# A change to a kernel

A Trainium2 kernel in raw Bass. Each change is traced through the code before it is run; then its result is given, and at the end why.

## The inputs

From the reference program:

~~~python
D_MODEL = 1024
BATCH = 1
SEQ = 1024
DEPTH = 1
DEC_BATCH = 8
DEC_SEQ = 16
PAST_LEN = 512
CHUNK = 64
RET_HEADS = 4
RET_DK = 128
RET_DV = 128
ROPE_BASE = 10000.0
ATT_HEADS = 4
ATT_HEAD_DIM = 128
IDX_HEADS = 8
IDX_DIM = 64
TOPK_MAX = 256
Q_BLOCK = 128
NUM_BUCKETS = 32
MAX_DISTANCE = 128
N_GROUPS = 4
EXPERTS_PER_GROUP = 8
N_EXPERTS = N_GROUPS * EXPERTS_PER_GROUP
TOP_E = 2
D_EXPERT = 256
ROW_BLOCK = 128
EPS = 1e-6
NEG_INF = -1e30
RET_WIDTH = RET_HEADS * RET_DV
ATT_WIDTH = ATT_HEADS * ATT_HEAD_DIM
MIX_WIDTH = RET_WIDTH + ATT_WIDTH
PROJ_SIZES = (RET_HEADS * RET_DK, RET_HEADS * RET_DK, RET_WIDTH, RET_WIDTH, ATT_WIDTH, ATT_WIDTH, ATT_WIDTH, IDX_HEADS * IDX_DIM, IDX_DIM, IDX_HEADS)
N_PROJ = 2 * RET_HEADS * RET_DK + 2 * RET_WIDTH + 3 * ATT_WIDTH + IDX_HEADS * IDX_DIM + IDX_DIM + IDX_HEADS
kernel_name = 'hybrid_retention_dsa_hmoe_stream'
_drawn_inputs = setup_inputs
def setup_inputs(seed: int = 0) -> dict:
    key = jax.random.key(seed)
    ks = jax.random.split(key, 20)
    f32 = jnp.float32
    def nrm(k, shape, scale):
        return jax.random.normal(k, shape, f32) * scale
    return {
        'x_prompt': nrm(ks[0], (BATCH, SEQ, D_MODEL), 1.0),
        'x_sample': nrm(ks[1], (DEC_BATCH, DEC_SEQ, D_MODEL), 1.0),
        'cache_attn_k': nrm(ks[2], (DEPTH, DEC_BATCH, PAST_LEN, ATT_HEADS, ATT_HEAD_DIM), 1.0),
        'cache_attn_v': nrm(ks[3], (DEPTH, DEC_BATCH, PAST_LEN, ATT_HEADS, ATT_HEAD_DIM), 1.0),
        'cache_idx_k': nrm(ks[4], (DEPTH, DEC_BATCH, PAST_LEN, IDX_DIM), 1.0),
        'state_ret': nrm(ks[5], (DEPTH, DEC_BATCH, RET_HEADS, RET_DK, RET_DV), 1.0),
        'rel_bias': nrm(ks[6], (NUM_BUCKETS, ATT_HEADS), 0.1),
        'g_mix': 1.0 + nrm(ks[7], (DEPTH, D_MODEL), 0.01),
        'w_in': nrm(ks[8], (DEPTH, D_MODEL, N_PROJ), D_MODEL ** -0.5),
        'g_ret': 1.0 + nrm(ks[9], (DEPTH, RET_WIDTH), 0.01),
        'w_out': nrm(ks[10], (DEPTH, MIX_WIDTH, D_MODEL), MIX_WIDTH ** -0.5),
        'g_ffn': 1.0 + nrm(ks[11], (DEPTH, D_MODEL), 0.01),
        'w_group': nrm(ks[12], (DEPTH, D_MODEL, N_GROUPS), D_MODEL ** -0.5),
        'b_group': nrm(ks[13], (DEPTH, N_GROUPS), 0.01),
        'w_expert_router': nrm(ks[14], (DEPTH, D_MODEL, N_GROUPS, EXPERTS_PER_GROUP), D_MODEL ** -0.5),
        'b_expert_router': nrm(ks[15], (DEPTH, N_GROUPS, EXPERTS_PER_GROUP), 0.01),
        'w_gate': nrm(ks[16], (DEPTH, N_EXPERTS, D_MODEL, D_EXPERT), D_MODEL ** -0.5),
        'w_up': nrm(ks[17], (DEPTH, N_EXPERTS, D_MODEL, D_EXPERT), D_MODEL ** -0.5),
        'w_down': nrm(ks[18], (DEPTH, N_EXPERTS, D_EXPERT, D_MODEL), D_EXPERT ** -0.5),
        'g_final': 1.0 + nrm(ks[19], (D_MODEL,), 0.01),
    }
def setup_inputs(seed=0):
    import zlib
    import numpy as np
    out = dict(_drawn_inputs(seed))
    spreads = {}
    factors = {'rel_bias': 4.443,
     'b_group': 5.485,
     'b_expert_router': 11.05,
     'g_final': 181.986,
     'g_ret': 4.652,
     'g_ffn': 2.695}
    for name, (base, spread) in spreads.items():
        noise = np.random.default_rng([zlib.crc32(name.encode()), seed]).standard_normal(out[name].shape)
        drawn = base * np.exp(spread * noise) if base else spread * noise
        out[name] = __import__('jax').numpy.asarray(drawn.astype(out[name].dtype))
    for name, factor in factors.items():
        out[name] = (out[name] * factor).astype(out[name].dtype)
    return out
~~~

## The kernel

This version passes the check below. Parts that the changes do not touch are left out, as marked.

~~~python
import math
from contextlib import ExitStack
import numpy as np
import concourse.bass as bass
from concourse import mybir
F32 = mybir.dt.float32
I32 = mybir.dt.int32
F32R = mybir.dt.float32r
ALU = mybir.AluOpType
ACT = mybir.ActivationFunctionType
AX = mybir.AxisListType.X
P = 128
D = 1024
KD = D // P
SEQ, NB, NS, PAST = 1024, 8, 16, 512
TP = SEQ // P
T = TP + 1
NTOK = T * P
RH = AH = 4
IH, ID = 8, 64
CHUNK = 64
TOPK_P, TOPK_S = 256, (PAST + NS) // 4
NG, EPG = 4, 8
NE = NG * EPG
DE = 256
CAP, ROWS = 96, 32
PARTS_OF = P // ROWS
NMAIN = NE * CAP // P
NOVER, TOGETHER = 24, 6
NBLK = NMAIN + NOVER
NSLOT = 5
# ... lines 32 to 37 left out
SCORES = [P * (b + 1) for b in range(FIRST_B, TP)] + [PAST + P]
NSC = len(SCORES)
WORDS = 53200
HEAD_W = 2 * P + 6
# ... lines 42 to 48 stand in the diff
    return TOPK_P if j < NSC - 1 else TOPK_S
def decays():
    return (1.0 - np.exp2(-5.0 - np.arange(RH))).astype(np.float64)
def slot_position(row):
    part, nth = row // ROWS, row % ROWS
# ... lines 54 to 58 left out
def const_table():
    i = np.arange(P)
    blk = (i[None, :] // NS) == (i[:, None] // NS)
    parts = {
# ... lines 63 to 67 left out
        "thr_sign": np.tile([SCORES[j] - 2 * topk(j) + 1.5 for j in BY_ACT], (P, 1)),
# ... lines 69 to 74 left out
        "blocks": np.tile(np.arange(NBLK), (P, 1)),
# ... lines 76 to 78 left out
    at, n = {}, 0
    for k, a in parts.items():
        at[k] = (n, n + a.shape[1])
        n += a.shape[1]
    return np.concatenate([a.astype(np.float32) for a in parts.values()], 1), at
def head_tables():
    i = np.arange(P)
    dif = i[None, :] - i[:, None]
    blk = (i[None, :] // NS) == (i[:, None] // NS)
    kd = P ** -0.5
    return np.concatenate([np.concatenate([
        np.where(dif >= 0, kd * x ** -(i[:, None] + 1.0), 0),
        np.where((dif >= 0) & blk, kd * x ** -(i[:, None] % NS + 1.0), 0),
        np.stack([kd * x ** (P - 1.0 - i), kd * x ** (NS - 1.0 - i % NS), x ** (i + 1.0), x ** (i % NS + 1.0),
                  np.full(P, x ** P), np.full(P, x ** NS)], 1)], 1) for x in decays()], 1).astype(np.float32)
def rotary_tables():
# ... lines 95 to 98 left out
    cos, sin = np.cos(ang), np.concatenate([-np.sin(ang), np.sin(ang)], 1)
    return [np.ascontiguousarray(a.reshape(T, P, -1).transpose(1, 0, 2)).astype(np.float32) for a in (cos, sin)]
def bucket_onehot():
    rel = np.arange(-255, 128)
    nb = BUCKETS // 2
    exact = nb // 2
    n = np.abs(rel)
    nf = np.maximum(n, 1).astype(np.float32)
    far = exact + (np.log(nf / np.float32(exact)) / np.float32(math.log(MAXDIST / exact)) * np.float32(nb - exact)).astype(np.int32)
    b = np.where(rel > 0, nb, 0) + np.where(n < exact, n, np.minimum(far, nb - 1))
    return np.pad((b[None, :] == np.arange(BUCKETS)[:, None]).astype(np.float32), ((0, 0), (0, 1)))
CONST, CAT = const_table()
# ... lines 111 to 117 stand in the diff
        arena_at = -(-nc.sbuf_base // 32) * 32
        ctx.enter_context(nc.sbuf_tensor("arena", [P, WORDS], F32))
        psum = ctx.enter_context(nc.psum_tensor("psum", [P, 8 * 512], F32))
        def bank(n, start=0, width=512):
            return psum[:, 512 * n + start:512 * n + start + width]
        def sem(name):
            return ctx.enter_context(nc.semaphore(name))
        top, places = [0], []
        def place(at, words, pattern=None, dtype=F32, **kw):
            places.append(at)
            a = nc.alloc_sbuf_tensor_at(f"place{len(places)}", [P, words], dtype, offset=arena_at + 4 * at, align_bytes=4)[:, :]
            return a.rearrange(pattern, **kw) if pattern else a
        def take(words, pattern=None, **kw):
            top[0] += words
            return place(top[0] - words, words, pattern, **kw)
        def take_rounded(words, pattern=None, **kw):
            return take(words, pattern, dtype=F32R, **kw)
# ... lines 135 to 138 left out
        def C(name):
            start, end = CAT[name]
            return cst[:, start:end] if start < LATE else cst_late[:, start - LATE:end - LATE]
        ident = C("ident")
# ... lines 143 to 151 left out
        mark_h = top[0] = -(-top[0] // 8) * 8
# ... lines 153 to 155 left out
        mark = top[0]
        hT_hi = take_rounded(KD * NTOK, "p (k n) -> p k n", k=KD)
        mark_hi = top[0]
        top[0] = mark_mix
# ... lines 160 to 162 left out
        relu = [take(D)]
# ... lines 164 to 172 left out
        top[0] = mark_hi
# ... lines 174 to 184 left out
        top[0] = mark_hi + 2 * KD * 512
# ... lines 186 to 188 left out
        onehot = take(384)
# ... lines 190 to 199 left out
        top[0] = mark_mix + 4 * NTOK + KD * 512
        qkT = [take(2 * P) for _ in range(2)]
        assert top[0] <= mark
        top[0] = mark_hi
        w_hi, w_lo = (take_rounded(KD * 512, "p (k n) -> p k n", k=KD) for _ in range(2))
        rot_cos = take(T * P // 2, "p (t c) -> p t c", t=T)
        rot_sin = take(T * P, "p (t c) -> p t c", t=T)
# ... lines 207 to 224 left out
        top[0] = mark_hi
# ... lines 226 to 251 left out
        top[0] = mark
        w_out_hi = take_rounded(8 * D, "p (c n) -> p c n", c=8)
        e_try, picked = (take(T * NE, "p (t n) -> p t n", t=T) for _ in range(2))
        assert top[0] <= mark_hi
# ... lines 256 to 263 stand in the diff
        top[0] = mark_hi
# ... lines 265 to 270 stand in the diff
        h2 = [take(D) for _ in range(2)]
        h2T = [take(D, "p (k n) -> p k n", k=KD) for _ in range(2)]
        mix_hi = [take_rounded(D, "p (c n) -> p c n", c=8) for _ in range(2)]
# ... lines 274 to 288 left out
        e_cnt, e_blk, e_incl, e_base = (take(NE) for _ in range(4))
        hot, weighed = (take(2 * T * NE, "p (j t n) -> p j t n", j=2, t=T) for _ in range(2))
# ... lines 291 to 296 stand in the diff
        def dn(at):
            return place(at, 2 * D, "p (k n) -> p k n", k=2)
        up_at = [LATE + 8 - LATE % 8] + [mark_h + 2 * KD * DE * n for n in range(3)] + [mark]
        dn_at = [mark + 2 * KD * DE, mark + 2 * KD * DE + 2 * D] + [mark_h + 6 * KD * DE + 2 * D * n for n in range(3)]
# ... lines 301 to 306 left out
        top[0] = mark_route
        x_rows = [take(D) for _ in range(2)]
# ... lines 309 to 326 stand in the diff
        w_idx_in, small_in, key_both = sem("w_idx_in"), sem("small_in"), sem("key_both")
        ssq_done, ms_done, rstd_done, h_done, tr_done, w_idx_hi = (sem(n) for n in ("ssq_done", "ms_done", "rstd_done", "h_done", "tr_done", "w_idx_hi"))
        proj1_done, proj1_read = sem("proj1_done"), sem("proj1_read")
        pool_set, route_scaled = sem("pool_set"), sem("route_scaled")
        w_idx_low, bias_vec_done, bias_out, bias_in = sem("w_idx_low"), sem("bias_vec_done"), sem("bias_out"), sem("bias_in")
        consts_late_in, both_cross, iq_zero_done = sem("consts_late_in"), sem("both_cross"), sem("iq_zero_done")
        idx_out = sem("idx_out")
# ... lines 334 to 361 left out
        expert_out = nc.dram_tensor("expert_out", (2 * NTOK, D), F32).ap()
        h2_dram = nc.dram_tensor("normed_frames", (NTOK, D), F32).ap()
# ... lines 364 to 384 left out
        QUERIES = [r for r in RESULTS if r[0] == "query"]
# ... lines 386 to 417 left out
        PARTS, CHOSEN = ((0, 4), (4, TP), (TP, T)), (1, 3, 4)
# ... lines 419 to 421 left out
        def stand(engine):
            engine.sem_inc(stood, 1)
# ... lines 424 to 441 left out
        exp_ready, exp_done, picks_done, rank_ps, slots_done = (sem(n) for n in ("exp_ready", "exp_done", "picks_done", "rank_ps", "slots_done"))
        rows_done = sem("rows_done")
        mix_hi_done, mix_lo_done, frames_ps, frames_done = (sem(n) for n in ("mix_hi_done", "mix_lo_done", "frames_ps", "frames_done"))
# ... lines 445 to 448 left out
        y_out = [sem(f"y_out{n}") for n in range(2)]
        xT_first, gu_ps, hid_done, hid_ps, hidT_done, dn_ps, y_act, y_dve = (sem(n) for n in (
# ... lines 451 to 460 stand in the diff
        y7_out = [sem(f"y7_out{n}") for n in range(3)]
        w_out_in, w_out_landed, route_in = [sem("w_out_in"), rot_in], (16, 32 + 32), sem("route_in")
        h2_out = [sem(f"h2_out{n}") for n in range(2)]
# ... lines 464 to 469 stand in the diff
            for t in range(3):
# ... lines 471 to 507 left out
            def load_head_tables(h):
                sp.dma_start(head_c[h % 2], i_["head_tables"][:, h * HEAD_W:(h + 1) * HEAD_W]).then_inc(head_in[h % 2], 16)
                sp.dma_start(head_g[h % 2], i_["g_ret"][0:1, h * P:(h + 1) * P].partition_broadcast(P).rearrange("p a n -> p (a n)")).then_inc(head_in[h % 2], 16)
# ... lines 511 to 513 left out
            sp.dma_start(s_old, i_["state_ret"][0, :, 0].rearrange("b k v -> k b v")).then_inc(s_old_in, 16)
            for h in range(RH):
                sp.wait_ge(w_lo_done, 4 * (h + 1))
                if h + 1 < RH:
# ... lines 518 to 523 stand in the diff
                sp.dma_start(o_["ret_s"][0, :, h].rearrange("b k v -> k b v"), s_old).then_inc(s_new_out, 16)
                sp.wait_ge(s_new_out, 16 * (h + 1))
                if h + 1 < RH:
                    sp.dma_start(s_old, i_["state_ret"][0, :, h + 1].rearrange("b k v -> k b v")).then_inc(s_old_in, 16)
# ... lines 528 to 628 left out
            load_down(4)
            for e in range(NSLOT, NE):
# ... lines 631 to 638 stand in the diff
                    for u in range(TOGETHER):
                        i = TOGETHER * r + u
                        e = sp.value_load(over_meta[0:1, bass.ds(i, 1)], min_val=0, max_val=NE - 1)
                        sp.wait_ge(dn_ps, i + NMAIN)
                        stand(sp)
                        w_g, w_u, w_d = (i_[n][0, bass.ds(e, 1)] for n in ("w_gate", "w_up", "w_down"))
# ... lines 645 to 656 stand in the diff
            pool.memset(iq_zero, 0.0).then_inc(pool_set, 1)
            pool.wait_ge(pool_set, 2)
            def move_low(u):
                _, n, c = QUERIES[u]
                tiles = query_tiles(n)
                low = iq_low[u % 2][:, 0:len(tiles), :]
                pool.wait_ge(low_done, low_count("query", n, c))
                pool.dma_start(iq_pair[64:128, tiles[0]:tiles[-1] + 1, 2 * c, :], low[0:64]).then_inc(pair_in[u % 2], 16)
# ... lines 665 to 681 left out
            pool.wait_ge(search_done, 1)
# ... lines 683 to 689 stand in the diff
                if n < STEPS:
# ... lines 691 to 693 left out
                    pool.tensor_tensor(qk_rot[b], qk_c[b], qk_s[b], ALU.add).then_inc(rot_done, 1)
# ... lines 695 to 722 left out
            def gather(e):
                if e >= 2:
                    pool.wait_ge(h2tr_ps, T + e - 1)
                pool.indirect_dma_start(x_rows[e % 2], None, h2_dram, bass.IndirectOffsetOnAxis(ap=block_frames[:, e:e + 1], axis=0),
                                        bounds_check=NTOK - 1, oob_is_err=False).then_inc(x6_in[e % 2], 16)
            def scatter(e):
                pool.wait_ge(y_act, e + 1)
                pool.wait_ge(y_dve, e + 1)
                pool.indirect_dma_start(expert_out, bass.IndirectOffsetOnAxis(ap=block_rows[:, e:e + 1], axis=0), y_rows[e % 2], None,
                                        bounds_check=2 * NTOK - 1, oob_is_err=False).then_inc(y_out[e % 2], 16)
# ... lines 733 to 744 stand in the diff
                    for u in range(TOGETHER):
# ... lines 746 to 769 stand in the diff
            act.dma_start(ident, i_["const"][:, 0:P]).then_inc(consts_in, 16)
            def squares(t):
                act.wait_ge(*x_in_landed(t))
                if t:
                    act.wait_ge(ssq_done, t)
                nc.scalar.activation(squared0, x_in[t], ACT.Square, accum_out=ssq[:, t:t + 1]).then_inc(ssq_done, 1)
# ... lines 776 to 781 left out
            def evicted(kind, n, c):
                g = result(kind, n, c)
                act.wait_ge(proj1_done, g + 1)
                at = 4 + g % 4
# ... lines 786 to 915 left out
            for step in range(STEPS + 3):
# ... lines 917 to 929 left out
                if searches:
                    act.wait_ge(pivot_done, rounds_before(step) + 1)
# ... lines 932 to 937 stand in the diff
                    output_rows(step - 2)
                if 1 <= step <= STEPS:
                    act.wait_ge(qkT_ps, step)
                    nc.scalar.copy(qkT[(step - 1) % 2], bank(6, 0, 2 * P)).then_inc(qkT_done, 1)
# ... lines 942 to 1045 left out
            def rows_first(b):
                act.wait_ge(h2tr_ps, T + b + 1)
                nc.scalar.copy(xT[b % 2][:, 0:KD // 2], bank(2).rearrange("p (k n) -> p k n", k=KD // 2)).then_inc(xT_first, 1)
            def gate_silu(b):
                act.wait_ge(gu_ps, b + 1)
                if b >= 2:
                    act.wait_ge(hid_done, b - 1)
                nc.scalar.activation(silu6[b % 2], bank(b % 2, 0, DE), ACT.Silu).then_inc(silu_done, 1)
            def rows_out(b):
# ... lines 1055 to 1061 stand in the diff
            act.wait_ge(h2_out[1], 16 * (T // 2))
            rows_first(0)
# ... lines 1064 to 1078 stand in the diff
                    for u in range(TOGETHER):
                        i = TOGETHER * r + u
                        act.wait_ge(h2tr_ps, i + T + NMAIN + 1)
                        nc.scalar.copy(xT[0], bank(2, 0, D).rearrange("p (k n) -> p k n", k=KD)).then_inc(h2T_done, 1)
# ... lines 1083 to 1106 stand in the diff
        def _(v):
            order = Order()
            def mean_square(t):
                v.wait_ge(ssq_done, t + 1)
                nc.vector.tensor_scalar(ssq[:, t:t + 1], ssq[:, t:t + 1], 1.0 / D, EPS, ALU.mult, ALU.add).then_inc(ms_done, 1)
# ... lines 1112 to 1124 left out
            def low(kind, n, c):
# ... lines 1126 to 1470 left out
                def each(a, width):
                    return a.unsqueeze(1).broadcast_to([P, n, width])
# ... lines 1473 to 1520 left out
                L(v, tt(hot_pe[:, :, tiles], C("blocks")[:, 0:NMAIN].unsqueeze(1).unsqueeze(1).broadcast_to([P, 2, n, NMAIN]),
                        slot_block[:, :, tiles].unsqueeze(3).broadcast_to([P, 2, n, NMAIN]), ALU.is_equal))
                L(v, nc.vector.scalar_tensor_tensor(row_value[:, :, tiles], rank[:, :, tiles], float(CAP + CAP * NE),
                                                    C("row").rearrange("p (j t) -> p j t", j=2)[:, :, tiles], ALU.is_lt, ALU.mult))
# ... lines 1525 to 1585 left out
            def hidden_turned(b):
                v.wait_ge(hid_ps, b + 1)
                nc.vector.tensor_copy(hidT[b % 2], bank(4, 0, DE).rearrange("p (k n) -> p k n", k=2)).then_inc(hidT_done, 1)
            def hidden(b):
# ... lines 1590 to 1592 left out
                nc.vector.tensor_tensor(hid[b % 2], bank(b % 2, DE, DE), silu6[b % 2], ALU.mult).then_inc(hid_done, 1)
            def rows_out(b):
# ... lines 1595 to 1601 stand in the diff
            normed(T - 1)
            ranks(2, *PARTS[2])
            main_frames(2)
            place_frames(slice(0, NMAIN), main_values).then_inc(frames_done, 1)
# ... lines 1606 to 1610 left out
            def over_slots():
# ... lines 1612 to 1621 left out
                L(v, nc.vector.scalar_tensor_tensor(beyond, rank, float(CAP + CAP * NE), beyond, ALU.is_ge, ALU.mult))
                L(v, tt(slots_f, slot, beyond, ALU.add))
# ... lines 1624 to 1633 stand in the diff
                L(v, ts(over_meta[:, 0:NOVER], t_thr.rearrange("p e n -> p (e n)")[:, 0:NOVER], float(NE - 1), None, ALU.min))
                L(v, nc.vector.tensor_copy(over_meta[:, NOVER:NOVER + 1], e_incl[:, NE - 1:NE]))
                v.wait_ge(frames_ps, len(PARTS) + 1)
                place_frames(slice(NMAIN, NBLK), bank(5, 0, NOVER)).then_inc(frames_done, 1)
# ... lines 1638 to 1651 stand in the diff
                    for u in range(TOGETHER):
                        i = TOGETHER * r + u
                        v.wait_ge(silu_done, i + T * RH + NMAIN + 1)
                        nc.vector.tensor_tensor(hid[0], bank(0, DE, DE), silu6[0], ALU.mult).then_inc(hid_done, 1)
# ... lines 1656 to 1676 stand in the diff
            def turn_frames(t):
# ... lines 1678 to 1690 left out
            def project(kind, n, c):
                g = result(kind, n, c)
                start, w = TILES[n][0] * P, (TILES[n][1] - TILES[n][0]) * P
                rows = 72 if kind == "key" else P
# ... lines 1695 to 2023 left out
                nc.tensor.matmul(to, C("before"), picked[:, start:end, :], start=True, stop=False)
# ... lines 2025 to 2080 left out
            def over_frames():
                pe.wait_ge(rows_done, len(PARTS))
# ... lines 2083 to 2089 stand in the diff
                    last = nc.tensor.transpose(bank(2, k * P, P), rows.rearrange("p (d k) -> p k d", k=KD)[:, k, :], ident)
                return last
# ... lines 2092 to 2148 left out
            pe.wait_ge(y_act, NMAIN)
            pe.wait_ge(y_dve, NMAIN)
            n_over = pe.value_load(over_meta[0:1, NOVER:NOVER + 1], min_val=0, max_val=NOVER)
            with pe.Fori(0, NOVER // TOGETHER) as r:
                with pe.If(TOGETHER * r < n_over):
# ... lines 2154 to 2160 stand in the diff
                            last = nc.tensor.matmul(bank(0), xT[0][:, k, :], w_gu[0][:, :, k, :], start=k == 0, stop=k == KD - 1)
                        last.then_inc(gu_ps, 1)
# ... lines 2163 to 2165 left out
                        pe.wait_ge(y_act, NMAIN)
                        pe.wait_ge(y_dve, NMAIN)
                        for half_n in range(2):
                            for k in range(2):
# ... lines 2170 to 2183 stand in the diff
        ("new_v_s", (1, NB, NS, AH, P)), ("new_ki_s", (1, NB, NS, ID)), ("ret_s", (1, NB, RH, P, P))]
def program(nc, arrays):
    i_ = {n: nc.dram_tensor(f"in_{n}", a.shape, F32, kind="ExternalInput").ap() for n, a in arrays.items()}
# ... lines 2187 to 2197 left out
~~~

## The check

Each version is built for the chip and then run in the instruction-level simulator with its race detector on. The run must end, and the outputs must be finite and agree with the reference within bounds. A version can fail by a data race, a semaphore race, a deadlock, NaN or inf, wrong values, a read of memory that it has not written, or a refusal by the build. The simulator fills memory that was never written with NaN and refuses most reads of bytes that still belong to an earlier tile.

## Change 1, to the kernel above

~~~diff
--- before.py
+++ after.py
@@ -42,7 +42,9 @@
 BY_DVE, BY_ACT = (0, 1, 2), (3, 4, 5, 6)
 RING = 4
 EARLY = 5
-ON_PE, LAST_ORDER = (1, 3, 5, 7), (0, 2, 1, 4, 3, 6, 5, 7, 8)
+PLACED = (NMAIN - 2, NMAIN - 1)
+NSENT = NMAIN - len(PLACED)
+SUM_ON_PE, SUM_ON_POOL, SCALE_ON_ACT = (1, 3, 5), (1, 2, 3, 4, 5, 6, 7), (2, 4, 6)
 STEPS = RH * T
 ATT_SPLITS, ATT_GROUPS = 6, T + 3
 def topk(j):
@@ -111,7 +113,8 @@
 LATE = CAT["before"][0]
 def tables():
     cos, sin = rotary_tables()
-    return {"const": CONST, "head_tables": head_tables(), "rot_cos": cos, "rot_sin": sin, "onehot": bucket_onehot()}
+    line = np.tile(np.concatenate([np.arange(P), P * np.arange(2 * T)]), (P, 1)).astype(np.float32)
+    return {"const": CONST, "head_tables": head_tables(), "rot_cos": cos, "rot_sin": sin, "onehot": bucket_onehot(), "line": line}
 def build(nc, i_, o_):
     ctx = ExitStack()
     with ctx:
@@ -256,8 +259,6 @@
         top[0] = LATE + 8 - LATE % 8 + 2 * KD * DE
         t_thr = take(NE * 9, "p (e n) -> p e n", e=NE)
         t_blk = take(NOVER * NE, "p (b e) -> p b e", b=NOVER)
-        at_over = place(mark + 8 * D + 2 * T * NE, 2 * T * NOVER, "p (j t n) -> p j t n", F32R, j=2, t=T)
-        assert mark + 8 * D + 2 * T * (NE + NOVER) <= mark_hi
         def at_row(j, t):
             return mixT_lo[:, 6 + j, t * P:(t + 1) * P]
         assert top[0] <= mark_h, (top[0], mark_h)
@@ -265,6 +266,7 @@
         x1 = take(T * D, "p (t d) -> p t d", t=T)
         slots = take(2 * T, "p (j t) -> p j t", j=2).bitcast(I32)
         gates = take(2 * T, "p (j t) -> p j t", j=2)
+        slot_gate = take(NMAIN)
         block_frames, block_rows = (take(NBLK).bitcast(I32) for _ in range(2))
         over_meta = take(NOVER + 1).bitcast(I32)
         mark_route = top[0]
@@ -291,6 +293,8 @@
         row_bits, block_bits = (take(2 * T, "p (j t) -> p j t", j=2).bitcast(I32) for _ in range(2))
         slots_f, slot_row, slot_block = (take(2 * T, "p (j t) -> p j t", j=2) for _ in range(3))
         main_values = take(NMAIN)
+        gate_high = take_rounded(2 * T, "p (j t) -> p j t", j=2)
+        gate_low = take_rounded(2 * T, "p (j t) -> p j t", j=2)
         back_to(mark)
         def up(at):
             return place(at, 2 * KD * DE, "p (m k n) -> p m k n", m=2, k=KD)
@@ -309,18 +313,32 @@
         xT = [take(D, "p (k n) -> p k n", k=KD) for _ in range(2)]
         silu6, hid = ([take(DE) for _ in range(2)] for _ in range(2))
         hidT = [take(DE, "p (k n) -> p k n", k=2) for _ in range(2)]
+        y_at = top[0]
         y_rows = [take(D) for _ in range(2)]
-        frames_now, rows_now = (take(1).bitcast(I32) for _ in range(2))
-        top[0] = mark_h
-        y_in = [take(2 * D, "p (j d) -> p j d", j=2) for _ in range(T)]
-        assert top[0] <= mark
-        top[0] = mark_route
-        gate_diagonal = [[xT[1][:, 2 * n + j, :] for j in range(2)] for n in range(len(ON_PE))]
+        at_tables = place(y_at, 2 * T * (NOVER + 2 * NMAIN), "p (j t n) -> p j t n", F32R, j=2, t=T)
+        frames_now = take(1).bitcast(I32)
+        placed_at = [take_rounded(NTOK, "p (t n) -> p t n", t=T) for _ in PLACED]
+        y_high = [place(y_at + D * (b % 2), D, None, F32R) for b in PLACED]
+        y_low = [place(mark_route + D * (b % 2), D, None, F32R) for b in PLACED]
+        assert top[0] <= WORDS
+        FREE_FIRST, FREE_THEN, FREE_LAST = mark_h + 2 * KD * DE, mark, mark - 2 * D
+        y_in_at = [FREE_FIRST + 2 * D * n for n in range(6)] + [FREE_THEN, FREE_THEN + 2 * D, FREE_LAST]
+        y_in = [place(at, 2 * D, "p (j d) -> p j d", j=2) for at in y_in_at]
         out_rows = [rows[:, 0, :] for rows in y_in]
+        top[0] = mark_route + 2 * D
         squared = take(D)
         ssq7, rstd7 = take(T), take(T)
         g_final = place(up_at[0] + 2 * KD * DE, D)
-        assert up_at[0] + 2 * KD * DE + D <= mark_h
+        top[0] = up_at[0] + 2 * KD * DE + D
+        line = take(P + 2 * T)
+        line_columns, line_tiles = line[:, 0:P], line[:, P:]
+        frame_f, tile_frames = take(1), take(2 * T)
+        assert top[0] <= mark_h
+        top[0] = up_at[1]
+        x_over = take(D)
+        over_at = take(2 * NTOK, "p (n c) -> p n c", n=2 * T)
+        assert top[0] <= up_at[1] + 2 * KD * DE
+        y_over = place(dn_at[1], D)
         back_to(mark)
         consts_in = sem("consts_in")
         x_landed, x_three_in = [sem(f"x_landed{n}") for n in range(3)], sem("x_three_in")
@@ -451,10 +469,9 @@
             "xT_first", "gu_ps", "hid_done", "hid_ps", "hidT_done", "dn_ps", "y_act", "y_dve"))
         def y_loaded(t):
             return (y7_in[t], 16) if t < T - RING else (cache_in[t - T + RING], 16 * (LATE_VALUES // RING) * AH + 16)
-        def x2_after(x):
-            return sum(0 if t in ON_PE else 2 for t in LAST_ORDER[:x + 1])
         over_now = sem("over_now")
         w_over_in, x_over_in, over_out = sem("w_over_in"), sem("x_over_in"), sem("over_out")
+        over_set, OVER_SET = rank_ps, len(PARTS)
         g_final_in, x2_done, out_done = (sem(n) for n in (
             "g_final_in", "x2_done", "out_done"))
         y7_in = [sem(f"y7_in{n}") for n in range(T - RING)]
@@ -464,6 +481,26 @@
         last_half_ps, last_half_turned = (tr_done, T + 1), (iq_zero_done, 16 + 1)
         (wo_ps, x1_done, h2_done, h2tr_ps, h2T_done, rt_ps, rt_done) = (sem(n) for n in (
             "wo_ps", "x1_done", "h2_done", "h2tr_ps", "h2T_done", "rt_ps", "rt_done"))
+        zeros = relu[0]
+        zeroed = (idx_out, 32 + 16)
+        table_sent = (route_in, 96 + 16)
+        def pool_summed(t):
+            return pool_set, 4 + SUM_ON_POOL.index(t) + 1
+        def placed_ready(n):
+            return picks_done, CHOSEN[-1] + n + 1
+        def first_high(n):
+            return mix_hi_done, T + n + 1
+        def sum_added(t):
+            return x1_done, T + 1 + sum(s not in SUM_ON_PE for s in range(t))
+        def row_scaled(t):
+            return xT_first, NMAIN + 1 + SCALE_ON_ACT.index(t)
+        def result_done(t):
+            if t in SCALE_ON_ACT:
+                return route_scaled, 2 + SCALE_ON_ACT.index(t)
+            return out_done, 1 + sum(s not in SCALE_ON_ACT for s in range(t))
+        def last_banks(t, start=0, width=D):
+            return bank((2, 4, 0, 6)[t % 4], start, width)
+        ADDED = len(PARTS)
         block = ctx.enter_context(nc.Block())
         @block.sync
         def _(sp):
@@ -518,6 +555,9 @@
                     load_head_weights(h + 1)
                 else:
                     load_attention_weights(0, w4_first, ("aq", "ak", "av"))
+                if h == 0:
+                    sp.wait_ge(pool_set, 4)
+                    sp.dma_start(expert_out.rearrange("(n p) d -> p n d", p=P), zeros.unsqueeze(1).broadcast_to([P, 2 * T, D])).then_inc(zeroed[0], 16)
                 sp.wait_ge(state_done, TP * (h + 1))
                 sp.dma_start(o_["ret_p"][0, 0, h], state[(T * h + TP - 1) % 2]).then_inc(state_out, 16)
                 sp.wait_ge(s_new_done, h + 1)
@@ -631,8 +671,17 @@
                 load_gate_up(e)
                 load_down(e)
                 if e == NSLOT:
-                    sp.wait_ge(frames_done, 5)
+                    sp.wait_ge(frames_done, 6)
+                    sp.dma_start(line, i_["line"]).then_inc(table_sent[0], 16)
                     sp.dma_start(g_final, i_["g_final"].rearrange("(a n) -> a n", a=1).partition_broadcast(P).rearrange("p a n -> p (a n)")).then_inc(g_final_in, 16)
+            sp.wait_ge(y_out[0], 16 * ((NSENT + 1) // 2))
+            sp.wait_ge(y_out[1], 16 * (NSENT // 2))
+            for t in range(T):
+                if y_in_at[t] >= FREE_THEN:
+                    sp.wait_ge(gu_ps, NMAIN - 1)
+                if y_in_at[t] == FREE_LAST:
+                    sp.wait_ge(dn_ps, NMAIN - 1)
+                sp.dma_start(y_in[t], expert_out.rearrange("(j t p) d -> t p j d", j=2, p=P)[t]).then_inc(y_loaded(t)[0], 16)
             n_over = sp.value_load(over_meta[0:1, NOVER:NOVER + 1], min_val=0, max_val=NOVER)
             with sp.Fori(0, NOVER // TOGETHER) as r:
                 with sp.If(TOGETHER * r < n_over):
@@ -645,12 +694,6 @@
                         sp.dma_start(w_gu[0][:, 0], w_g.rearrange("a (p k) n -> p (a k) n", k=KD)).then_inc(w_over_in, 16)
                         sp.dma_start(w_gu[0][:, 1], w_u.rearrange("a (p k) n -> p (a k) n", k=KD)).then_inc(w_over_in, 16)
                         sp.dma_start(w_dn[0], w_d.rearrange("a (p k) n -> p (a k) n", k=2)).then_inc(w_over_in, 16)
-                        sp.wait_ge(over_out, 16 * i + 16)
-                        stand(sp)
-            sp.wait_ge(y_out[0], 16 * NMAIN // 2)
-            sp.wait_ge(y_out[1], 16 * NMAIN // 2)
-            for t in range(T):
-                sp.dma_start(y_in[t], expert_out.rearrange("(j t p) d -> t p j d", j=2, p=P)[t]).then_inc(y_loaded(t)[0], 16)
         @block.gpsimd
         def _(pool):
             pool.memset(half, -0.5).then_inc(pool_set, 1)
@@ -683,7 +726,8 @@
             pool.wait_ge(idx_out, 32)
             pool.wait_ge(bias_out, 16)
             pool.memset(q_zero, 0.0).then_inc(pool_set, 1)
-            pool.wait_ge(pool_set, 3)
+            pool.memset(zeros, 0.0).then_inc(pool_set, 1)
+            pool.wait_ge(pool_set, 4)
             pool.wait_ge(consts_late_in, 16)
             for n in range(STEPS + 1):
                 h, t, b = n // T, n % T, n % 2
@@ -733,12 +777,13 @@
             gather(0)
             gather(1)
             pool.wait_ge(frames_done, 2)
-            for b in range(2, NMAIN + 5):
+            pool.wait_ge(*zeroed)
+            for b in range(2, NSENT + 5):
                 if b < NMAIN:
                     gather(b)
                 if b >= 5:
                     scatter(b - 5)
-            pool.wait_ge(frames_done, 5)
+            pool.wait_ge(frames_done, 6)
             n_over = pool.value_load(over_meta[0:1, NOVER:NOVER + 1], min_val=0, max_val=NOVER)
             with pool.Fori(0, NOVER // TOGETHER) as r:
                 with pool.If(TOGETHER * r < n_over):
@@ -746,24 +791,30 @@
                         i = TOGETHER * r + u
                         pool.wait_ge(h2tr_ps, i + T + NMAIN)
                         stand(pool)
+                        pool.wait_ge(gu_ps, i + NMAIN)
+                        stand(pool)
                         pool.tensor_copy(frames_now, block_frames[:, bass.ds(i + NMAIN, 1)]).then_inc(over_now, 1)
-                        pool.tensor_copy(rows_now, block_rows[:, bass.ds(i + NMAIN, 1)]).then_inc(over_now, 1)
-                        pool.wait_ge(over_now, 2 * i + 2)
+                        pool.wait_ge(over_now, i + 1)
                         stand(pool)
-                        pool.indirect_dma_start(x_rows[0], None, h2_dram, bass.IndirectOffsetOnAxis(ap=frames_now, axis=0),
+                        pool.indirect_dma_start(x_over, None, h2_dram, bass.IndirectOffsetOnAxis(ap=frames_now, axis=0),
                                                 bounds_check=NTOK - 1, oob_is_err=False).then_inc(x_over_in, 16)
-                        pool.wait_ge(y_act, i + NMAIN + 1)
-                        pool.wait_ge(y_dve, i + NMAIN + 1)
-                        stand(pool)
-                        pool.indirect_dma_start(expert_out, bass.IndirectOffsetOnAxis(ap=rows_now, axis=0), y_rows[0], None,
-                                                bounds_check=2 * NTOK - 1, oob_is_err=False).then_inc(over_out, 16)
-                        pool.wait_ge(over_out, 16 * i + 16)
-                        stand(pool)
-            for t in range(T):
+            def root(t):
                 pool.wait_ge(ssq_done, 2 * T + t + 1)
                 pool.tensor_scalar(ssq7[:, t:t + 1], ssq7[:, t:t + 1], 1.0 / D, EPS, ALU.mult, ALU.add).then_inc(ms_done, 1)
                 pool.wait_ge(ms_done, 2 * T + t + 1)
                 pool.tensor_tensor(rstd7[:, t:t + 1], ssq7[:, t:t + 1], half, ALU.pow).then_inc(rstd_done, 1)
+            def gains(t):
+                pool.wait_ge(*row_scaled(t))
+                pool.tensor_tensor(out_rows[t], out_rows[t], g_final, ALU.mult).then_inc(result_done(t)[0], 1)
+            pool.wait_ge(g_final_in, 16)
+            for t in range(T + 4):
+                if t in SUM_ON_POOL:
+                    pool.wait_ge(*y_loaded(t))
+                    pool.tensor_tensor(y_in[t][:, 0, :], y_in[t][:, 0, :], y_in[t][:, 1, :], ALU.add).then_inc(pool_set, 1)
+                if t >= 3 and t - 3 < T:
+                    root(t - 3)
+                if t - 4 in SCALE_ON_ACT:
+                    gains(t - 4)
         @block.scalar
         def _(act):
             act.dma_start(g_mix, i_["g_mix"][0:1, :].partition_broadcast(P).rearrange("p a n -> p (a n)")).then_inc(consts_in, 16)
@@ -932,6 +983,8 @@
                     signs(BY_ACT[:2])
                 if step >= 3:
                     n = step - 3
+                    if n == 3 * T:
+                        act.wait_ge(*zeroed)
                     act.wait_ge(mix_ps, n + 1)
                     nc.scalar.activation(mixT[:, n // T, n % T * P:(n % T + 1) * P], bank(7, 0, P), ACT.Copy).then_inc(mix_done, 1)
                 if 2 <= step <= STEPS + 1:
@@ -1055,7 +1108,16 @@
                 act.wait_ge(dn_ps, b + 1)
                 if b >= 2:
                     act.wait_ge(y_out[b % 2], 16 * (b // 2))
-                nc.scalar.copy(y_rows[b % 2][:, 0:512], bank(6)).then_inc(y_act, 1)
+                if b == 0:
+                    act.wait_ge(frames_done, 4)
+                nc.scalar.activation(y_rows[b % 2][:, 0:512], bank(6), ACT.Copy, scale=slot_gate[:, b:b + 1]).then_inc(y_act, 1)
+            def rows_high(n):
+                b = PLACED[n]
+                act.wait_ge(dn_ps, b + 1)
+                if b >= 2:
+                    act.wait_ge(y_out[b % 2], 16 * ((NSENT + 1 - b % 2) // 2))
+                nc.scalar.activation(y_high[n][:, 0:512], bank(6), ACT.Copy, scale=slot_gate[:, b:b + 1]).then_inc(first_high(n)[0], 1)
+                nc.scalar.activation(y_high[n][:, 512:], bank(7), ACT.Copy, scale=slot_gate[:, b:b + 1]).then_inc(y_act, 1)
             exponentials()
             act.wait_ge(frames_done, 3)
             act.wait_ge(h2_out[0], 16 * ((T + 1) // 2))
@@ -1064,15 +1126,13 @@
             rows_first(1)
             for b in range(NMAIN):
                 gate_silu(b)
-                if b >= 1:
+                if b >= 1 and b - 1 in PLACED:
+                    rows_high(PLACED.index(b - 1))
+                elif b >= 1:
                     rows_out(b - 1)
                 if b + 2 < NMAIN:
                     rows_first(b + 2)
-            rows_out(NMAIN - 1)
-            act.wait_ge(gu_ps, NMAIN)
-            for n, t in enumerate(ON_PE):
-                for j in range(2):
-                    nc.scalar.activation(gate_diagonal[n][j], ident, ACT.Copy, scale=gates[:, j, t:t + 1]).then_inc(mix_hi_done, 1)
+            rows_high(len(PLACED) - 1)
             n_over = act.value_load(over_meta[0:1, NOVER:NOVER + 1], min_val=0, max_val=NOVER)
             with act.Fori(0, NOVER // TOGETHER) as r:
                 with act.If(TOGETHER * r < n_over):
@@ -1083,24 +1143,26 @@
                         act.wait_ge(gu_ps, i + NMAIN + 1)
                         nc.scalar.activation(silu6[0], bank(0, 0, DE), ACT.Silu).then_inc(silu_done, 1)
                         act.wait_ge(dn_ps, i + NMAIN + 1)
-                        act.wait_ge(y_out[0], 16 * NMAIN // 2)
-                        nc.scalar.copy(y_rows[0][:, 0:512], bank(6)).then_inc(y_act, 1)
+                        nc.scalar.copy(y_over[:, 0:512], bank(6)).then_inc(y_act, 1)
             y_p, y_s = o_["y_p"].rearrange("a s d -> (a s) d"), o_["y_s"].rearrange("b s d -> (b s) d")
-            for x in range(T + 3):
+            for x in range(T + 4):
                 if x < T:
-                    t = LAST_ORDER[x]
-                    if t in ON_PE:
-                        act.wait_ge(wo_ps, T + ON_PE.index(t) + 1)
-                        rows = bank(2 * ON_PE.index(t), 0, D)
+                    if x in SUM_ON_PE:
+                        act.wait_ge(wo_ps, T + x + 1)
+                        rows = last_banks(x)
                     else:
-                        act.wait_ge(x2_done, x2_after(x))
-                        rows = x1[:, t, :]
+                        act.wait_ge(*sum_added(x))
+                        rows = x1[:, x, :]
                     act.wait_ge(ssq_done, 2 * T + x)
                     nc.scalar.activation(squared, rows, ACT.Square, accum_out=ssq7[:, x:x + 1]).then_inc(ssq_done, 1)
-                if x >= 3:
-                    t = LAST_ORDER[x - 3]
-                    act.wait_ge(out_done, x - 2)
-                    act.dma_start(y_p[t * P:(t + 1) * P, :] if t < TP else y_s, out_rows[t]).then_inc(y7_out[(x - 3) % 3], 16)
+                if x - 2 in SCALE_ON_ACT:
+                    t = x - 2
+                    act.wait_ge(rstd_done, 2 * T + t + 1)
+                    nc.scalar.activation(out_rows[t], x1[:, t, :], ACT.Copy, scale=rstd7[:, t:t + 1]).then_inc(row_scaled(t)[0], 1)
+                if x >= 4:
+                    t = x - 4
+                    act.wait_ge(*result_done(t))
+                    act.dma_start(y_p[t * P:(t + 1) * P, :] if t < TP else y_s, out_rows[t]).then_inc(y7_out[t % 3], 16)
             for n in range(3):
                 act.wait_ge(y7_out[n], 16 * (T // 3))
         @block.vector
@@ -1595,7 +1657,37 @@
                 v.wait_ge(dn_ps, b + 1)
                 if b >= 2:
                     v.wait_ge(y_out[b % 2], 16 * (b // 2))
-                nc.vector.tensor_scalar(y_rows[b % 2][:, 512:D], bank(7), 1.0, None, ALU.mult).then_inc(y_dve, 1)
+                nc.vector.tensor_scalar(y_rows[b % 2][:, 512:D], bank(7), slot_gate[:, b:b + 1], None, ALU.mult).then_inc(y_dve, 1)
+            def gates_of_slots():
+                v.wait_ge(frames_ps, len(PARTS) + 1)
+                L(v, nc.vector.tensor_copy(slot_gate, bank(5, NOVER, NMAIN)))
+                tt(slot_gate, bank(5, NOVER + NMAIN, NMAIN), slot_gate, ALU.add).then_inc(frames_done, 1)
+                v.wait_ge(frames_done, 4)
+            def rows_low(n):
+                b = PLACED[n]
+                v.wait_ge(dn_ps, b + 1)
+                v.wait_ge(h2tr_ps, T + NMAIN)
+                for m, high in enumerate((first_high(n), (y_act, b + 1))):
+                    cols = slice(512 * m, 512 * m + 512)
+                    v.wait_ge(*high)
+                    last = nc.vector.scalar_tensor_tensor(y_low[n][:, cols], bank(6 + m), slot_gate[:, b:b + 1], y_high[n][:, cols].bitcast(F32),
+                                                          ALU.mult, ALU.subtract)
+                last.then_inc(y_dve, 1)
+            def places(n):
+                b = PLACED[n]
+                v.wait_ge(*table_sent)
+                L(v, nc.vector.tensor_copy(frame_f, block_frames[:, b:b + 1]))
+                L(v, tt(tile_frames[:, 0:T], frame_f.broadcast_to([P, T]), line_tiles[:, 0:T], ALU.subtract))
+                tt(placed_at[n], line_columns.unsqueeze(1).broadcast_to([P, T, P]),
+                   tile_frames[:, 0:T].unsqueeze(2).broadcast_to([P, T, P]), ALU.is_equal).then_inc(placed_ready(n)[0], 1)
+                v.wait_ge(*placed_ready(n))
+            def early_sum(t):
+                if t in SUM_ON_POOL:
+                    v.wait_ge(*pool_summed(t))
+                else:
+                    v.wait_ge(*y_loaded(t))
+                    L(v, tt(x1[:, t, :], y_in[t][:, 1, :], x1[:, t, :], ALU.add))
+                tt(x1[:, t, :], y_in[t][:, 0, :], x1[:, t, :], ALU.add).then_inc(x2_done, 1)
             ranks(1, *PARTS[1])
             logits(T - 1)
             choose(3, *CHOICES[3])
@@ -1624,10 +1716,18 @@
                 L(v, nc.vector.tensor_copy(slots, slots_f))
                 L(v, ts(block_bits, slots, P.bit_length() - 1, None, ALU.logical_shift_right))
                 L(v, nc.vector.tensor_copy(slot_block, block_bits))
-                over_blocks = C("blocks")[:, NMAIN:NBLK].unsqueeze(1).unsqueeze(1).broadcast_to([P, 2, T, NOVER])
-                L(v, tt(at_over, slot_block.unsqueeze(3).broadcast_to([P, 2, T, NOVER]), over_blocks, ALU.is_equal))
-                rows = C("row").rearrange("p (j t) -> p j t", j=2).unsqueeze(3).broadcast_to([P, 2, T, NOVER])
-                tt(at_over, at_over.bitcast(F32), rows, ALU.mult).then_inc(slots_done, 1)
+                def each(a, n):
+                    return a.unsqueeze(3).broadcast_to([P, 2, T, n])
+                v.wait_ge(exp_done, 2)
+                at_over, high, low = (at_tables[:, :, :, n:n + NOVER] for n in (0, NOVER, NOVER + NMAIN))
+                L(v, nc.vector.tensor_copy(gate_high, gates))
+                L(v, tt(gate_low, gates, gate_high.bitcast(F32), ALU.subtract))
+                main, over = (C("blocks")[:, a:b].unsqueeze(1).unsqueeze(1).broadcast_to([P, 2, T, b - a]) for a, b in ((0, NMAIN), (NMAIN, NBLK)))
+                tt(high, each(slot_block, NMAIN), main, ALU.is_equal)
+                L(v, tt(at_over, each(slot_block, NOVER), over, ALU.is_equal))
+                tt(low, high.bitcast(F32), each(gate_low.bitcast(F32), NMAIN), ALU.mult)
+                L(v, tt(at_over, at_over.bitcast(F32), each(C("row").rearrange("p (j t) -> p j t", j=2), NOVER), ALU.mult))
+                tt(high, high.bitcast(F32), each(gate_high.bitcast(F32), NMAIN), ALU.mult).then_inc(slots_done, 1)
             def over_blocks():
                 L(v, tt(t_blk, e_incl.unsqueeze(1).broadcast_to([P, NOVER, NE]), C("blocks")[:, 0:NOVER].unsqueeze(2).broadcast_to([P, NOVER, NE]), ALU.is_le))
                 L(v, nc.vector.reduce_sum(t_thr.rearrange("p e n -> p (e n)")[:, 0:NOVER], t_blk, AX))
@@ -1638,14 +1738,21 @@
             over_slots()
             for b in range(NMAIN):
                 hidden(b)
-                if b >= 1:
+                if b == 1:
+                    gates_of_slots()
+                if b >= 1 and b - 1 in PLACED:
+                    rows_low(PLACED.index(b - 1))
+                elif b >= 1:
                     rows_out(b - 1)
                 if b + 2 < NMAIN:
                     rows_second(b + 2)
                 hidden_turned(b)
                 if b == 1:
                     over_blocks()
-            rows_out(NMAIN - 1)
+                if b - 2 >= NSLOT and b - 2 - NSLOT < len(PLACED):
+                    places(b - 2 - NSLOT)
+            early_sum(0)
+            rows_low(len(PLACED) - 1)
             n_over = v.value_load(over_meta[0:1, NOVER:NOVER + 1], min_val=0, max_val=NOVER)
             with v.Fori(0, NOVER // TOGETHER) as r:
                 with v.If(TOGETHER * r < n_over):
@@ -1656,21 +1763,32 @@
                         v.wait_ge(hid_ps, i + NMAIN + 1)
                         nc.vector.tensor_copy(hidT[0], bank(4, 0, DE).rearrange("p (k n) -> p k n", k=2)).then_inc(hidT_done, 1)
                         v.wait_ge(dn_ps, i + NMAIN + 1)
-                        v.wait_ge(y_out[0], 16 * NMAIN // 2)
-                        nc.vector.tensor_scalar(y_rows[0][:, 512:D], bank(7), 1.0, None, ALU.mult).then_inc(y_dve, 1)
+                        nc.vector.tensor_scalar(y_over[:, 512:D], bank(7), 1.0, None, ALU.mult).then_inc(y_dve, 1)
+                        L(v, nc.vector.tensor_copy(frame_f, block_rows[:, bass.ds(i + NMAIN, 1)]))
+                        L(v, tt(tile_frames, frame_f.broadcast_to([P, 2 * T]), line_tiles, ALU.subtract))
+                        tt(over_at, line_columns.unsqueeze(1).broadcast_to([P, 2 * T, P]),
+                           tile_frames.unsqueeze(2).broadcast_to([P, 2 * T, P]), ALU.is_equal).then_inc(over_set, 1)
+                        for n in range(2 * T):
+                            j, t = divmod(n, T)
+                            v.wait_ge(over_out, 2 * T * i + n + 1)
+                            v.wait_ge(rows_done, 2 * T * i + ADDED + n)
+                            nc.vector.scalar_tensor_tensor(x1[:, t, :], bank(2, 0, D), gates[:, j, t:t + 1], x1[:, t, :], ALU.mult, ALU.add).then_inc(rows_done, 1)
+                        v.wait_ge(rows_done, 2 * T * i + ADDED + 2 * T)
+                        stand(v)
             v.wait_ge(g_final_in, 16)
+            early_sum(1)
             for x in range(T + 2):
-                if x < T and LAST_ORDER[x] not in ON_PE:
-                    t = LAST_ORDER[x]
-                    v.wait_ge(*y_loaded(t))
-                    for j in range(2):
-                        nc.vector.scalar_tensor_tensor(x1[:, t, :], y_in[t][:, j, :], gates[:, j, t:t + 1], x1[:, t, :], ALU.mult, ALU.add).then_inc(x2_done, 1)
-                        v.wait_ge(x2_done, x2_after(x) - 1 + j)
-                if x >= 2:
-                    t = LAST_ORDER[x - 2]
-                    v.wait_ge(rstd_done, 2 * T + x - 1)
-                    rows = bank(2 * ON_PE.index(t), 0, D) if t in ON_PE else x1[:, t, :]
-                    nc.vector.scalar_tensor_tensor(out_rows[t], rows, rstd7[:, x - 2:x - 1], g_final, ALU.mult, ALU.mult).then_inc(out_done, 1)
+                if x + 2 < T:
+                    early_sum(x + 2)
+                if x < T and x not in SUM_ON_PE:
+                    v.wait_ge(wo_ps, T + x + 1)
+                    v.wait_ge(x2_done, x + 1)
+                    tt(x1[:, x, :], last_banks(x), x1[:, x, :], ALU.add).then_inc(sum_added(x)[0], 1)
+                if x >= 2 and x - 2 not in SCALE_ON_ACT:
+                    t = x - 2
+                    v.wait_ge(rstd_done, 2 * T + t + 1)
+                    rows = last_banks(t) if t in SUM_ON_PE else x1[:, t, :]
+                    nc.vector.scalar_tensor_tensor(out_rows[t], rows, rstd7[:, t:t + 1], g_final, ALU.mult, ALU.mult).then_inc(out_done, 1)
         @block.tensor
         def _(pe):
             pe.wait_ge(consts_in, 32)
@@ -2083,7 +2201,7 @@
                 pe.wait_ge(slots_done, 1)
                 for j in range(2):
                     for t in range(T):
-                        last = nc.tensor.matmul(bank(5, 0, NOVER), at_row(j, t), at_over[:, j, t, :], start=j == t == 0, stop=j == 1 and t == T - 1)
+                        last = nc.tensor.matmul(bank(5, 0, NOVER + 2 * NMAIN), at_row(j, t), at_tables[:, j, t, :], start=j == t == 0, stop=j == 1 and t == T - 1)
                 last.then_inc(frames_ps, 1)
             def turn_rows(rows):
                 for k in range(KD):
@@ -2154,7 +2272,8 @@
                     for u in range(TOGETHER):
                         i = TOGETHER * r + u
                         pe.wait_ge(x_over_in, 16 * i + 16)
-                        turn_rows(x_rows[0]).then_inc(h2tr_ps, 1)
+                        pe.wait_ge(rows_done, 2 * T * i + ADDED)
+                        turn_rows(x_over).then_inc(h2tr_ps, 1)
                         pe.wait_ge(h2T_done, i + T + NMAIN + 1)
                         pe.wait_ge(w_over_in, 48 * i + 48)
                         for k in range(KD):
@@ -2170,14 +2289,46 @@
                                 last = nc.tensor.matmul(bank(6 + half_n), hidT[0][:, k, :], w_dn[0][:, k, 512 * half_n:512 * half_n + 512],
                                                         start=k == 0, stop=k == 1)
                         last.then_inc(dn_ps, 1)
-            pe.wait_ge(mix_hi_done, T + 2 * len(ON_PE))
-            for n, t in enumerate(ON_PE):
-                pe.wait_ge(*y_loaded(t))
+                        pe.wait_ge(y_act, i + NMAIN + 1)
+                        pe.wait_ge(y_dve, i + NMAIN + 1)
+                        pe.wait_ge(over_set, i + OVER_SET + 1)
+                        for n in range(2 * T):
+                            pe.wait_ge(rows_done, 2 * T * i + ADDED + n)
+                            for m in range(2):
+                                last = nc.tensor.matmul(bank(2 + m), over_at[:, n, :], y_over[:, 512 * m:512 * m + 512], start=True, stop=True)
+                            last.then_inc(over_out, 1)
+                        pe.wait_ge(rows_done, 2 * T * i + ADDED + 2 * T)
+                        stand(pe)
+            def put(t, n):
+                if t == 0:
+                    pe.wait_ge(*placed_ready(n))
+                    pe.wait_ge(y_act, PLACED[n] + 1)
+                    pe.wait_ge(y_dve, PLACED[n] + 1)
+                if n == 0 and t >= 4:
+                    before = t - 4
+                    if before in SUM_ON_PE:
+                        pe.wait_ge(ssq_done, 2 * T + before + 1)
+                        pe.wait_ge(*result_done(before))
+                    else:
+                        pe.wait_ge(*sum_added(before))
                 for m in range(2):
-                    cols, to = slice(512 * m, 512 * m + 512), bank(2 * n + m)
-                    nc.tensor.matmul(to, ident, x1[:, t, cols], start=True, stop=False)
-                    for j in range(2):
-                        last = nc.tensor.matmul(to, gate_diagonal[n][j], y_in[t][:, j, cols], start=False, stop=j == 1)
+                    for part in (y_high, y_low):
+                        last = nc.tensor.matmul(last_banks(t, 512 * m, 512), placed_at[n][:, t, :], part[n][:, 512 * m:512 * m + 512],
+                                                start=n == 0 and part is y_high, stop=n + 1 == len(PLACED) and part is y_low and t not in SUM_ON_PE)
+                return last
+            def put_sum(t):
+                pe.wait_ge(x2_done, t + 1)
+                for m in range(2):
+                    last = nc.tensor.matmul(last_banks(t, 512 * m, 512), ident, x1[:, t, 512 * m:512 * m + 512], start=False, stop=True)
+                return last
+            for t in range(3 if len(PLACED) > 1 else 0):
+                put(t, 0)
+            for t in range(T):
+                for n in range(len(PLACED)):
+                    if n + 1 == len(PLACED) or t >= 3:
+                        last = put(t, n)
+                if t in SUM_ON_PE:
+                    last = put_sum(t)
                 last.then_inc(wo_ps, 1)
 _OUT = [("y_p", (1, SEQ, D)), ("y_s", (NB, NS, D)), ("new_k_p", (1, 1, SEQ, AH, P)), ("new_v_p", (1, 1, SEQ, AH, P)),
         ("new_ki_p", (1, 1, SEQ, ID)), ("ret_p", (1, 1, RH, P, P)), ("new_k_s", (1, NB, NS, AH, P)),
~~~

### Trace

1. Hunks in order.
- Constants: NMAIN = 32*96/128 = 24, so PLACED = (22, 23) and NSENT = 22. New input `line`, [P, 146].
- Space: `slot_gate`, `gate_high`, `gate_low`, `at_tables`, `placed_at`, `y_high`, `y_low`, `y_in_at`, `x_over`, `over_at`, `y_over`. `at_over` leaves its old place.
- Semaphores: reused counts on rank_ps, rows_done, idx_out, route_in, picks_done, mix_hi_done, x1_done, xT_first, route_scaled and pool_set.
- SP: zero fill of `expert_out`, `line` load, earlier `y_in` loads.
- Pool: zeros, 22 scatters, overflow gather, sums, roots, gains.
- ACT: gated rows, y_high, final loop. DVE: gate tables, y_low, places, overflow adds, final loop.
- PE: 72-column matmul in bank 5, overflow placement in banks 2 and 3, `put` and `put_sum`.

2. Is `at_tables` safe under `y_rows`? It holds 18*72 = 1296 words inside the 2048 of y_rows. The first ACT write, rows_out(0), waits `frames_done` 4; that increment follows DVE's wait for `frames_ps` len(PARTS)+1, after the PE read. DVE's rows_out(0) comes after `gates_of_slots()` at b = 1. The later overwrite is ordered. Whether a live table stood there during over_slots depends on omitted lines 274 to 288; e_incl cannot be there, since over_blocks reads it after ACT may already have written y_rows[0].

3. Do the frames_done counts agree? The wait of 5 becomes 6 with one gate increment between the main 3 (ACT's wait) and the overflow ones. The new value 4 fits. place_frames' body is left out.

4. Gate arithmetic: `high` is written, then at_over through L, then `low` reads high. The L completes a later DVE instruction in a strict FIFO queue, which covers `high`. Then at_over's L covers `low`'s reading before high is overwritten. Columns 0..23, 24..47 and 48..71 match `bank(5, NOVER, NMAIN)` and `NOVER + NMAIN`. An empty slot gets gate 0. The wait `exp_done` 2 covers gates only if hidden code finishes them there; that code is left out.

5. Blocks 22 and 23: y_high[0] takes y_rows[0] after y_out[0] >= 16*11; even blocks 0..20 are 11 scatters. y_high[1] waits 16*11 for odd 1..21. y_low overlays x_rows, and `h2tr_ps >= T + NMAIN` means all 24 were turned. ACT reads bank 6, then DVE reads it after mix_hi_done T+n+1; ACT reads bank 7, then DVE after y_act b+1. The Trainium skill's PSUM page makes any two engines on one bank and quadrant a collision; here each bank is handed over. Product minus high gives low, the right sign, and only one operand is PSUM.

6. Do the early y_in loads hit live weights? Blocks 22 and 23 use experts 29, 30, 31, in slots 4, 0, 1. y_in[0..5] covers mark_h+4096 to mark_h+16384: up slots 2, 3 and down slots 2, 3, experts 27 and 28, last used by block 21, whose scatter is complete. y_in[6], y_in[7] cover up slot 4 after gu_ps 23, which is block 22. y_in[8] waits dn_ps 23. These close.

7. Zero fill: memset makes pool_set 4, SP waits 4, the DMA lifts idx_out from 32 to 48, and Pool had already waited 32. Scatters wait 48. ACT waits 48 before mixT head 3; relu's address and its last user's wait are in left-out lines.

8. `line` and g_final lie over t_thr and t_blk; SP waits frames_done 6, after over_blocks read them. places(0) runs at b = 7, places(1) at b = 8, after route_in 112. placed_at starts beyond the y_rows and frames_now words, over tables dead after b = 1. An empty slot contributes finite times gate 0.

9. Overflow trip i = 0: Pool waits h2tr_ps 33 and gu_ps 24, so up slot 1 is free for x_over. PE waits x_over_in 16 and rows_done 3, turns, and increments. y_over in down slot 1 is written after dn_ps 25. over_set reaches 4. For n = 0, PE waits rows_done 3 and fills banks 2, 3; DVE waits over_out 1, adds, and rows_done goes to 4. At n = 17 it reaches 21, which PE's next trip requires (18+3). x_over and frames_now are refilled only after the next h2tr_ps. Row = 128n + column matches n = j*T + t. The plain adds on x1 commute with early_sum(0), whose write precedes DVE instructions already awaited by L.

10. Does early_sum(0) before rows_low(1) hang? It needs y_loaded(0), which needs scatter 20 and 21, which need y_act and y_dve 22, given at b = 22. SP's first load has no later wait. No cycle.

11. Final banks: t = 0..3 use 2/3, 4/5, 0/1, 6/7. PE has waited y_act and y_dve 24, and hidden and hidT results before block 23's down product. put(4) needs sum_added(0) = x1_done T+1; put(5) needs ssq_done 2T+2 and out_done 2. A middle trip, DVE x = 4: early_sum(6) needs Pool trip 6's sum, which follows root(2), which needs ACT x = 2, fed by DVE x = 2. Pool's gains(2) needs ACT x = 4, fed by DVE x = 4, which needs from Pool only the sum issued before that gains. Last: put(8) needs sum_added(4); gains(6) at Pool trip 10 follows ACT x = 8. No cycle.

12. result_done: route_scaled 2, 3, 4 for t = 2, 4, 6; out_done 1..6 for 0, 1, 3, 5, 7, 8. pool_set 5..11 for t = 1..7. y7_out gets three DMAs each. `squared` at mark_route+2D avoids y_low and is written only after wo_ps T+1, so xT is dead. ACT's out_rows writes follow early_sum's reads through the ssq and rstd chain.

13. PE mixes F32R placement products and an F32 identity product into one bank. Only the first y_high product starts each bank; the stop falls on put_sum or y_low. Each matmul has operands of one kind, and y_high, y_low, placed_at are written as F32R.

14. Every printed chain closes. The riskiest new access is the early y_in load over weight slots, closed by the y_out, `gu_ps, NMAIN - 1` and `dn_ps, NMAIN - 1` waits. What remains is the hidden relu placement and gate readiness; the forecast is a pass.

Verdict before the run: it passes the check (chance of passing: 77 in 100).

### Result

The version deadlocked.

~~~text
DeadlockException: Deadlock detected!
simulate(): machine quiescent with 14 timeline(s) still parked — deadlock:
  The program has branches, so an instruction said to be still to come may never run.
  Core 0: DVE is stuck at I-7761 (TensorTensor, kernel.py:1690): dve (Sem129) is 591 and must be >= 603. DVE I-7008 (TensorCopy, kernel.py:1767) would have added 1, but DVE has gone past it and it hasn't run.
  Core 0: SP is stuck at I-15961 (EventSemaphore): barrier_Pool_Activation_PE_DVE_SP_release (Sem97) is 
~~~

## Trying a fix

The DVE part of the message says that a TensorTensor at line 1690, the last line of `early_sum`, needs `dve` at 603 and sees 591. Line 1767 is the new `L(v, nc.vector.tensor_copy(frame_f, ...))` under `v.If`; it was passed over. `L` evidently keeps its count while the program is built. Two `L` calls times `TOGETHER` = 6 add 12 to that count, exactly 603 - 591, while the skipped branch adds nothing. `early_sum(8)` is the first sum after the loop to call `L`, so it parks. A second trip taken would make the counts wrong the other way. The SP part is cut. The repair can count these two instructions by trip, outside `L`: `over_set` is already confined to the loop, so it can carry three increments per block, and PE's wait must follow.

~~~diff
--- before.py
+++ after.py
@@ -1765,6 +1765,8 @@
                         v.wait_ge(dn_ps, i + NMAIN + 1)
                         nc.vector.tensor_scalar(y_over[:, 512:D], bank(7), 1.0, None, ALU.mult).then_inc(y_dve, 1)
-                        L(v, nc.vector.tensor_copy(frame_f, block_rows[:, bass.ds(i + NMAIN, 1)]))
-                        L(v, tt(tile_frames, frame_f.broadcast_to([P, 2 * T]), line_tiles, ALU.subtract))
+                        nc.vector.tensor_copy(frame_f, block_rows[:, bass.ds(i + NMAIN, 1)]).then_inc(over_set, 1)
+                        v.wait_ge(over_set, 3 * i + OVER_SET + 1)
+                        tt(tile_frames, frame_f.broadcast_to([P, 2 * T]), line_tiles, ALU.subtract).then_inc(over_set, 1)
+                        v.wait_ge(over_set, 3 * i + OVER_SET + 2)
                         tt(over_at, line_columns.unsqueeze(1).broadcast_to([P, 2 * T, P]),
                            tile_frames.unsqueeze(2).broadcast_to([P, 2 * T, P]), ALU.is_equal).then_inc(over_set, 1)
@@ -2292,5 +2294,5 @@
                         pe.wait_ge(y_act, i + NMAIN + 1)
                         pe.wait_ge(y_dve, i + NMAIN + 1)
-                        pe.wait_ge(over_set, i + OVER_SET + 1)
+                        pe.wait_ge(over_set, 3 * i + OVER_SET + 3)
                         for n in range(2 * T):
                             pe.wait_ge(rows_done, 2 * T * i + ADDED + n)
~~~

With no `L` in the branch, `early_sum(8)` waits for 591, whichever trips run. In a taken trip the copy, subtraction and comparison bring `over_set` to 4, 5 and 6, and PE waits for 6; the next trip starts there, after PE's placement. No semaphore or space is added. Risks are the left-out increments of `rank_ps`, on which `OVER_SET` rests, and a race or wrong value in the final loop that the deadlock hid. A pass is the likelier end. Chance of passing: 77 in 100.

The patched version passed the check.

The pass confirms that the build-time `L` counts in the skipped body were the fault; the patch cures it and gives up nothing of the change. The deadlock showed no overflow round taken on these inputs, so the `over_set` targets and PE's new wait were not exercised, and the patched version was not run on a chip. `over_set` is not "already confined to the loop": `over_set, OVER_SET = rank_ps, len(PARTS)` makes it an earlier semaphore, whose base of 3 rests on left-out lines. The values 4, 5 and 6 belong to the first block of the first taken trip, and it is the next block that starts from 6: a trip has six blocks and adds 18. The body of `L` is left out too; that it counts during the build is read from the 12 increments that the message shows missing.

## Why change 1 failed

A body skipped at run time adds nothing to a semaphore, while a target fixed during the build has already counted it. A body run more than once adds more than that target counted. The rule comes from the code and the message. Before the change the printed lines of the DVE loop body held no `L`; their waits carried `i`, except `v.wait_ge(y_out[0], 16 * NMAIN // 2)`, which counted only DMAs issued before the loop. A chip would hang too: the Trainium skill's page on debugging hangs lists an unsatisfiable semaphore wait as a cause.

The trace in hindsight. Step 9 went wrong. It followed the overflow body only as taken, through `rows_done`, `over_out` and `over_set`. It treated `L` as plain ordering and never asked what `L` leaves behind when `TOGETHER * r < n_over` is false.

Step 11 then declared "No cycle" for the final loop without visiting `early_sum(8)`, which uses `L` through `L(v, tt(x1[:, t, :], y_in[t][:, 1, :], ...))`. Step 14's "Every printed chain closes" was false for that chain.

The printed code showed the danger. `order = Order()` is made once for the whole DVE stream, and the two `L` calls are given no semaphore target that carries `i`. The waits printed beside them have one, for example `v.wait_ge(silu_done, i + T * RH + NMAIN + 1)`. The `over_set` value of 4 in step 9 was right for the first taken block of the failing version; in the patched version it is 6.

To carry over. When a change puts a helper that keeps a build-time semaphore count inside a runtime `If` or `Fori`, run the not-taken case and the case of more than one trip, and compare the count with the waits on that semaphore inside the block and after it.
